# A change to a kernel

A Trainium2 kernel in raw Bass. Each change is traced through the code before it is run; then its result is given, and at the end why.

## The inputs

From the reference program:

~~~python
D_MODEL = 1024
BATCH = 1
SEQ = 2048
DEPTH = 1
HEAD_DIM = 64
N_Q_HEADS = 8
N_KV_HEADS = 2
GROUP = N_Q_HEADS // N_KV_HEADS
ATTN_WIDTH = N_Q_HEADS * HEAD_DIM
KV_WIDTH = N_KV_HEADS * HEAD_DIM
WINDOW = 128
BLOCK = 128
ROT_DIM = HEAD_DIM // 4
ROPE_THETA = 500000.0
CONV_WIDTH = D_MODEL - ATTN_WIDTH
CONV_K = 3
MIX_WIDTH = ATTN_WIDTH + CONV_WIDTH
IN_SPLITS = [ATTN_WIDTH, KV_WIDTH, KV_WIDTH, ATTN_WIDTH,
             CONV_WIDTH, CONV_WIDTH, CONV_WIDTH, CONV_WIDTH]
IN_WIDTH = sum(IN_SPLITS)
EPS = 1e-5
kernel_name = "hybrid_swa_sink_shortconv_block"
_drawn_inputs = setup_inputs
def setup_inputs(seed: int = 0) -> dict:
    key = jax.random.key(seed)
    ks = jax.random.split(key, 8)
    f32 = jnp.float32
    x = jax.random.normal(ks[0], (BATCH, SEQ, D_MODEL), f32)
    norm_g = 1.0 + 0.02 * jax.random.normal(ks[1], (D_MODEL,), f32)
    w_in = jax.random.normal(ks[2], (D_MODEL, IN_WIDTH), f32) * D_MODEL ** -0.5
    sinks = 0.5 * jax.random.normal(ks[3], (N_Q_HEADS,), f32)
    conv_w = jax.random.normal(ks[4], (CONV_K, CONV_WIDTH), f32) * CONV_K ** -0.5
    w_out = jax.random.normal(ks[5], (MIX_WIDTH, D_MODEL), f32) * MIX_WIDTH ** -0.5
    final_g = 1.0 + 0.02 * jax.random.normal(ks[6], (D_MODEL,), f32)
    return {"x": x, "norm_g": norm_g, "w_in": w_in, "sinks": sinks,
            "conv_w": conv_w, "w_out": w_out, "final_g": final_g}
def setup_inputs(seed=0):
    import zlib
    import numpy as np
    out = dict(_drawn_inputs(seed))
    spreads = {}
    factors = {'norm_g': 3.397, 'sinks': 64.0, 'final_g': 7.503}
    for name, (base, spread) in spreads.items():
        noise = np.random.default_rng([zlib.crc32(name.encode()), seed]).standard_normal(out[name].shape)
        drawn = base * np.exp(spread * noise) if base else spread * noise
        out[name] = __import__('jax').numpy.asarray(drawn.astype(out[name].dtype))
    for name, factor in factors.items():
        out[name] = (out[name] * factor).astype(out[name].dtype)
    return out
~~~

## The kernel

This version passes the check below. Parts that the changes do not touch are left out, as marked.

~~~python
from contextlib import ExitStack
import concourse.bass as bass
from concourse import mybir
ALU = mybir.AluOpType
ACT = mybir.ActivationFunctionType
F32 = mybir.dt.float32
F32R = mybir.dt.float32r
P = 128
D_MODEL = 1024
SEQ = 2048
HEAD_DIM = 64
N_Q_HEADS = 8
N_KV_HEADS = 2
GROUP = N_Q_HEADS // N_KV_HEADS
CONV_K = 3
ROT_DIM = HEAD_DIM // 4
EPS = 1e-5
SCALE = HEAD_DIM ** -0.5
MASKED = -3.0e38
T = 512
CHUNKS = SEQ // T
BLOCKS = T // P
KT = D_MODEL // P
PAIRS = N_Q_HEADS // 2
CONVS = 4
UNITS = N_KV_HEADS * BLOCKS
COL = {"Q": 0, "K": 4, "V": 5, "A": 6, "B": 10, "C": 14, "H": 18, "G": 22}
ITEMS = [("K", 0), ("V", 0), ("Q", 0), ("Q", 1),
         ("H", 0), ("C", 0), ("G", 0), ("B", 0),
         ("Q", 2), ("Q", 3),
         ("H", 1), ("C", 1), ("G", 1), ("B", 1),
         ("H", 2), ("C", 2), ("G", 2), ("B", 2),
         ("A", 0), ("A", 1),
         ("H", 3), ("C", 3), ("G", 3), ("B", 3),
         ("A", 2), ("A", 3)] + [("O", m) for m in range(KT)]
N = len(ITEMS)
N_IN = N - KT
RING3 = [j % 3 for j in range(N - 1)] + [1]
MADE = [i for i in ITEMS if i[0] in "BA"]
MIX_TILE = {i: (i[1] if i[0] == "A" else PAIRS + i[1]) for i in MADE}
GATES = [i for i in ITEMS if i[0] in "GA"]
ROPED = [i for i in ITEMS if i[0] in "KQ"]
KQV = [i for i in ITEMS if i[0] in "KQV"]
FROM_ACT = [i for i in ITEMS if i[0] in "KVQHGA"]
V_TURN = 3
HEAD = 10
QK_SLOT = [7 + 2 * u for u in range(UNITS)]
TURN_SLOT = [s + 2 for s in QK_SLOT]
PV_SLOT = [s + 3 for s in QK_SLOT]
SQUARE_SLOT = [14 + k for k in range(KT)]
SUM_SLOT, SPREAD_SLOT, COPY_SLOT = 23, 25, N_IN + 1
HIGH_SLOT = [N_IN] + [N_IN + k for k in range(KT - 1)]
LOW_SLOT = [s + 1 for s in HIGH_SLOT]
R_SUM_SLOT, R_SPREAD_SLOT = 2, 3
FINISH_SLOT = [4, 5, 5, 6, 6, 7, 8, 8]
STEPS_ROPE = 4
STEPS_CONV = 6
STEPS_H = 2
def at(c, per, k):
    return c * per + k
def primed(c, per, k):
    return c * per + per + k
def wait_alone(eng, sem, value, passed):
    eng.wait_ge(sem, value)
    eng.sem_inc(passed, 1)
def before(j):
    for back in (0, 1):
        for i in range(j - 1 if not back else N - 1, -1, -1):
            if RING3[i] == RING3[j]:
                return i, back
def hybrid_layer(nc, x_t, g_in_t, w_items, sinks, taps_t, g_fin_t, rope, out_t):
    with ExitStack() as ctx:
        def sb(name, shape, dt=F32):
            return ctx.enter_context(nc.sbuf_tensor(name, shape, dt))
        def ps(name, shape):
            return ctx.enter_context(nc.psum_tensor(name, shape, F32))
        def sem(name):
            return ctx.enter_context(nc.semaphore(name))
# ... lines 79 to 81 left out
        xn_lo = sb("xn_lo", [P, KT, T], F32R)
        mix_hi = sb("mix_hi", [P, KT, T], F32R)
        mix_lo = sb("mix_lo", [P, KT, T], F32R)
        x_next = sb("x_next", [P, KT, T])
# ... lines 86 to 96 left out
        attn = sb("attn", [P, PAIRS, T])
# ... lines 98 to 101 left out
        th = sb("th", [P, T])
        sq = sb("sq", [P, 2, T])
        acc = sb("acc", [P, T])
# ... lines 105 to 131 left out
        x_first = [sem(f"x_first{t}") for t in range(KT)]
# ... lines 133 to 152 left out
        tanh_done = sem("tanh_done")
# ... lines 154 to 156 left out
        one_made = sem("one_made")
        squared = sem("squared")
        w_lo = sem("w_lo")
        rope_step = sem("rope_step")
# ... lines 161 to 169 left out
        silu_done = sem("silu_done")
        gated = sem("gated")
        made = sem("made")
        mix_lo_done = sem("mix_lo_done")
        xn_lo_done = sem("xn_lo_done")
        h_added = sem("h_added")
        finished = sem("finished")
        added_up = sem("added_up")
        mean_done = sem("mean_done")
        last_finished = sem("last_finished")
        signs = sem("signs")
        consts_made = sem("consts_made")
        r_done = sem("r_done")
        rope_scaled = sem("rope_scaled")
        v_scaled = sem("v_scaled")
        h_scaled = sem("h_scaled")
        g_scaled = sem("g_scaled")
        y_scaled = sem("y_scaled")
        band_done = sem("band_done")
        pool_passed = sem("pool_passed")
        dve_passed = sem("dve_passed")
        def came(j):
            return RING3[:j + 1].count(RING3[j]), RING3.count(RING3[j])
        def released(j):
            kind, n = ITEMS[j]
            if kind == "O":
                return h_added, KT, n + 1
            if kind == "C":
                return conv_step, STEPS_CONV * CONVS, STEPS_CONV * n + 2
            if kind in "KVQHGA":
                return copied, len(FROM_ACT), FROM_ACT.index(ITEMS[j]) + 1
            return made, len(MADE), MADE.index(ITEMS[j]) + 1
        def norm_in(c):
            return 2 * c
        def norm_fin(c):
            return 2 * c + 3
        NORMS = 2 * CHUNKS
        def by_chunk(eng, slots):
            slots(0, range(HEAD), True)
            with eng.Fori(0, CHUNKS - 1) as c:
                slots(c, range(HEAD, N), False)
                slots(c + 1, range(HEAD), False)
            slots(CHUNKS - 1, range(HEAD, N), True)
        block = ctx.enter_context(nc.Block())
        @block.sync
        def _(sp):
            def load_x_first(k):
                sp.dma_start(x_next[:, k], x_t[0, :, k]).then_inc(x_first[k], 16)
            sp.dma_start(g_in[:, :], g_in_t).then_inc(g_in_sbuf, 16)
            load_x_first(0)
            def slots(c, these, edge):
                for j in these:
                    i, back = before(j)
                    count, per = came(j)
                    sp.wait_ge(w_lo, primed(c, N, i + 1 - N * back))
                    sp.dma_start(w_raw[:, RING3[j]], w_items[j]).then_inc(w_in_sbuf[RING3[j]], 16)
                    if j == 0 and these.start == 0 and edge:
                        for k in range(1, KT):
                            load_x_first(k)
                    if j == 1:
                        sp.wait_ge(rope_step, primed(c, STEPS_ROPE * len(ROPED), 0))
                        sp.dma_start(rope_t[:, :, :], rope[:, bass.ds(c, 1)].rearrange("p o a t -> p (o a) t"))\
                            .then_inc(rope_in, 16)
# ... lines 233 to 238 left out
        def _(pool):
# ... lines 240 to 250 left out
                               base=-1, pattern=[[1, 2 * P]], channel_multiplier=-1).then_inc(consts_made, 1)
            pool.wait_ge(consts_made, 6)
            pool.affine_select(out=band[:, :], in_=band[:, :], compare_op=ALU.is_ge, fill=MASKED,
                               base=P, pattern=[[-1, 2 * P]], channel_multiplier=1).then_inc(consts_made, 1)
            pool.memset(band_0[:, 0:P], MASKED).then_inc(consts_made, 1)
            pool.wait_ge(consts_made, 8)
            pool.tensor_copy(band_0[:, P:], band[:, P:]).then_inc(consts_made, 1)
            pool.sem_inc(band_done, 1)
            pool.dma_start(h[:, :, :], x_t[0]).then_inc(h_in_sbuf, 16)
            def inverse_norm(number):
                wait_alone(pool, mean_done, number, pool_passed)
                pool.tensor_tensor(r[:, :], mean[:, :], minus_half[:, :], ALU.pow).then_inc(r_done, 1)
            def was_copied(c, j):
                wait_alone(pool, copied, primed(c, len(FROM_ACT), FROM_ACT.index(ITEMS[j]) + 1), pool_passed)
            def times_r(tile, done):
                pool.tensor_tensor(tile, tile, r_all[:, :], ALU.mult).then_inc(done, 1)
            def scale_rope(c):
                wait_alone(pool, rope_in, at(c, 16, 16), pool_passed)
                wait_alone(pool, r_copied, at(c, 1, 1), pool_passed)
                pool.tensor_tensor(rope_t[:, :, :], rope_t[:, :, :],
                                   r_all[:, None, :].broadcast_to([P, 2, T]), ALU.mult)\
                    .then_inc(rope_scaled, 1)
            def scale_h(c, j):
                was_copied(c, j)
                times_r(by_r[:, :], h_scaled)
                wait_alone(pool, h_scaled, at(c, STEPS_H * CONVS, STEPS_H * ITEMS[j][1] + 1), pool_passed)
                times_r(by_r[:, :], h_scaled)
            def slots(c, these, edge):
                for s in these:
                    if s == 1:
                        if edge:
                            inverse_norm(1)
                        scale_rope(c)
                    if s >= 1:
                        kind, n = ITEMS[s - 1]
                        if kind == "V":
                            was_copied(c, s - 1)
                            times_r(kq_raw[:, 1], v_scaled)
                        elif kind == "H":
                            scale_h(c, s - 1)
                        elif kind in "GA":
                            was_copied(c, s - 1)
                            times_r(by_r[:, :], g_scaled)
                        elif kind == "C":
                            wait_alone(pool, conv_step, primed(c, STEPS_CONV * CONVS, STEPS_CONV * n + 5),
                                       pool_passed)
                            times_r(y[:, :], y_scaled)
                    if s == R_SUM_SLOT and not edge:
                        inverse_norm(norm_fin(c - 1))
                    if s == HEAD and not edge:
                        wait_alone(pool, xn_lo_done, at(c, KT, KT), pool_passed)
                        pool.dma_start(x_next[:, :, :], x_t[bass.ds(c + 1, 1)].rearrange("c p k t -> p (c k) t"))\
                            .then_inc(x_in, 16)
                    if s == TURN_SLOT[BLOCKS] and not edge:
                        wait_alone(pool, max_done, at(c, UNITS * GROUP, (BLOCKS + 1) * GROUP), pool_passed)
                        pool.tensor_copy(band_0[:, 0:P], band[:, 0:P]).then_inc(band_done, 1)
                    if s == SUM_SLOT and not edge:
                        inverse_norm(norm_in(c + 1))
                    if s == HEAD - 1 and not edge:
                        wait_alone(pool, finished, primed(c, KT, 0), pool_passed)
                        pool.dma_start(out_t[bass.ds(c - 1, 1)].rearrange("c p k t -> p (c k) t"), h[:, :, :])\
                            .then_inc(stored, 16)
                        wait_alone(pool, stored, at(c, 16, 0), pool_passed)
                        pool.dma_start(h[:, :, :], x_t[bass.ds(c, 1)].rearrange("c p k t -> p (c k) t"))\
                            .then_inc(h_in_sbuf, 16)
# ... lines 316 to 318 left out
            pool.wait_ge(stored, 16 * (CHUNKS - 1))
        @block.scalar
        def _(act):
            def split_w(c, j):
                count, per = came(j)
                act.wait_ge(w_in_sbuf[RING3[j]], at(c, 16 * per, 16 * count))
                act.wait_ge(proj_done, primed(c, N, j - 1))
                act.activation(w_split[:, j % 2, 0], w_raw[:, RING3[j]], ACT.Copy).then_inc(w_hi, 1)
            def square(number, k, src):
                if k >= 2:
                    act.wait_ge(added_up, (KT - 1) * (number - 1) + max(1, k - 2))
                elif not (isinstance(number, int) and number == 1):
                    act.wait_ge(added_up, (KT - 1) * (number - 1))
                act.activation(sq[:, k % 2], src[:, k], ACT.Square).then_inc(squared, 1)
            def x_high(c, k):
                act.activation(xn_hi[:, k], x_next[:, k], ACT.Copy, scale=g_in[:, k:k + 1])\
                    .then_inc(xn_hi_done, 1)
            def copy_r(number):
                act.wait_ge(spread, number)
                act.activation(r_all[:, :], ps_s[:, 1], ACT.Copy).then_inc(r_copied, 1)
            def copy_out(c, j):
                kind, n = ITEMS[j]
                if (kind, n) not in FROM_ACT:
                    return
                act.wait_ge(proj_done, primed(c, N, j + 1))
                if kind in "KVQ":
                    dst = kq_raw[:, KQV.index((kind, n)) % 2]
                    if (kind, n) == ("Q", 1):
                        act.wait_ge(v_turned, at(c, 1, 1))
                else:
                    dst = by_r[:, :]
                    if kind == "G":
                        act.wait_ge(conv_step, primed(c, STEPS_CONV * CONVS, STEPS_CONV * n + 2))
                    else:
                        gates = len([i for i in ITEMS[:j] if i in GATES])
                        act.wait_ge(silu_done, primed(c, len(GATES), gates))
                act.activation(dst, ps_proj[RING3[j]][:, :], ACT.Copy).then_inc(copied, 1)
            def tanh(c, j):
                act.wait_ge(g_scaled, at(c, len(GATES), GATES.index(ITEMS[j]) + 1))
                act.activation(th[:, :], by_r[:, :], ACT.Tanh, scale=0.5).then_inc(tanh_done, 1)
            def high_part(c, j):
                kind, n = ITEMS[j]
                if kind in "KQ":
                    i = ROPED.index((kind, n))
                    act.wait_ge(rope_step, primed(c, STEPS_ROPE * len(ROPED), STEPS_ROPE * (i + 1)))
                if kind == "K":
                    act.activation(k_st[:, :, 0:P], k_st[:, :, T:T + P].bitcast(F32), ACT.Copy)\
                        .then_inc(kept, 1)
                    act.wait_ge(kept, at(c, 2, 1))
                    for kv in range(N_KV_HEADS):
                        src = rot_a[kv * HEAD_DIM:(kv + 1) * HEAD_DIM, :]
                        for half in range(2):
                            ins = act.activation(k_st[half * HEAD_DIM:(half + 1) * HEAD_DIM, 2 * kv, P:],
                                                 src, ACT.Copy)
                    ins.then_inc(kq_hi, 1)
                elif kind == "Q":
                    act.activation(q_st[0:HEAD_DIM, 2 * n], rot_a[0:HEAD_DIM, :], ACT.Copy)
                    act.activation(q_st[HEAD_DIM:P, 2 * n + 1], rot_a[HEAD_DIM:P, :], ACT.Copy)\
                        .then_inc(kq_hi, 1)
                elif kind in "BA":
                    act.wait_ge(made, primed(c, len(MADE), MADE.index((kind, n)) + 1))
                    act.activation(mix_hi[:, MIX_TILE[kind, n]], y[:, :], ACT.Copy, scale=0.5)\
                        .then_inc(mix_hi_done, 1)
            def v_high(c):
                act.wait_ge(v_turned, at(c, 1, 1))
                act.activation(v_st[:, 0], v_st[:, BLOCKS].bitcast(F32), ACT.Copy).then_inc(kept, 1)
                act.wait_ge(kept, at(c, 2, 2))
                act.activation(v_st[:, 1:, :, 0, :],
                               ps_o[:, :].rearrange("p (b k d) -> p b k d", b=BLOCKS, k=N_KV_HEADS),
                               ACT.Copy).then_inc(v_hi, 1)
            def normalize(c, un):
                act.wait_ge(inv_done, at(c, UNITS, un + 1))
                for i in range(GROUP):
                    ins = act.activation(probs[:, i], probs[:, i], ACT.Copy, scale=inv[:, i:i + 1])
                ins.then_inc(p_ready, 1)
            def exps(c, un):
                for i in range(GROUP):
                    act.wait_ge(max_done, at(c, UNITS * GROUP, un * GROUP + i + 1))
                    act.activation(probs[:, i], probs[:, i], ACT.Exp, bias=neg_max[:, i:i + 1],
                                   scale=-1.0, accum_out=row_sum[:, i:i + 1])
                act.wait_ge(off_done, at(c, UNITS, un + 1))
                act.activation(sink_exp[:, :], sink_off[:, :], ACT.Exp).then_inc(exp_done, 1)
            def probs_high(c, un):
                for kb in range(2):
                    act.wait_ge(p_turned, at(c, 2 * UNITS, 2 * un + kb + 1))
                    act.activation(pt_hi[:, kb], ps_t[:, kb], ACT.Copy).then_inc(pt_hi_done, 1)
            def copy_o(c, un):
                g, b = divmod(un, BLOCKS)
                pair = slice(g * GROUP // 2, (g + 1) * GROUP // 2)
                o = ps_o[:, :].rearrange("p (i e q) -> p i e q", i=GROUP // 2, e=2)
                act.wait_ge(pv_done, at(c, UNITS, un + 1))
                act.activation(attn[HEAD_DIM:P, pair, b * P:(b + 1) * P], o[0:HEAD_DIM, :, 1], ACT.Copy)
                act.activation(attn[0:HEAD_DIM, pair, b * P:(b + 1) * P], o[HEAD_DIM:P, :, 0], ACT.Copy)\
                    .then_inc(o_copied, 1)
            act.sem_inc(copied, len(FROM_ACT))
            act.wait_ge(consts_made, 1)
            act.activation(ones[:, :], u_tail[:, 0, 0:1], ACT.Exp).then_inc(one_made, 1)
            act.wait_ge(g_in_sbuf, 16)
            for k in range(KT):
                act.wait_ge(x_first[k], 16)
                x_high(0, k)
                if k == 0:
                    split_w(0, 0)
                if k == KT - 2:
                    split_w(0, 1)
            for k in range(KT):
                square(1, k, x_next)
            def slots(c, these, edge):
                for s in these:
                    if s + 1 == N and not edge:
                        split_w(c + 1, 0)
                    elif s + 1 < N and s != N_IN and not (s == 0 and edge):
                        split_w(c, s + 1)
                    if s >= 2 and s != N_IN + 1:
                        high_part(c, s - 2)
                    if s >= 1:
                        copy_out(c, s - 1)
                    if s == N_IN:
                        tanh(c, s - 1)
                        high_part(c, s - 1)
                        split_w(c, s + 1)
                    if s == V_TURN:
                        v_high(c)
                    if s in TURN_SLOT:
                        probs_high(c, TURN_SLOT.index(s))
                    if s in PV_SLOT:
                        copy_o(c, PV_SLOT.index(s))
                    if s - 1 in QK_SLOT:
                        normalize(c, QK_SLOT.index(s - 1))
                    if s in QK_SLOT:
                        exps(c, QK_SLOT.index(s))
                    if s >= 1 and ITEMS[s - 1] in GATES and s != N_IN:
                        tanh(c, s - 1)
                    if s == 1 and edge:
                        copy_r(1)
                    if s == 0 and not edge:
                        act.wait_ge(h_added, primed(c, KT, 0))
                        square(norm_fin(c - 1), KT - 1, h)
                    if s > N_IN:
                        m = s - N_IN - 1
                        act.wait_ge(h_added, primed(c, KT, m + 1))
                        square(NORMS if edge else norm_fin(c), m, h)
                    if s in SQUARE_SLOT and not edge:
                        k = SQUARE_SLOT.index(s)
                        if k == 0:
                            act.wait_ge(x_in, at(c + 1, 16, 0))
                        square(norm_in(c + 1), k, x_next)
                    if s == COPY_SLOT and not edge:
                        copy_r(norm_in(c + 1))
                    for k in range(KT):
                        if s == HIGH_SLOT[k] and not edge:
                            x_high(c + 1, k)
            by_chunk(act, slots)
            act.wait_ge(h_added, primed(CHUNKS - 1, KT, KT))
            square(NORMS, KT - 1, h)
        @block.vector
        def _(dve):
            def split_w(c, j):
                dve.wait_ge(w_hi, at(c, N, j + 1))
                dve.tensor_tensor(w_split[:, j % 2, 1], w_raw[:, RING3[j]],
                                  w_split[:, j % 2, 0].bitcast(F32), ALU.subtract).then_inc(w_lo, 1)
            def add_up(number, k):
                dve.wait_ge(squared, KT * (number - 1) + k + 1)
                if k == 1:
                    dve.tensor_tensor(acc[:, :], sq[:, 0], sq[:, 1], ALU.add).then_inc(added_up, 1)
                elif k > 1:
                    dve.wait_ge(added_up, (KT - 1) * (number - 1) + k - 1)
                    dve.tensor_tensor(acc[:, :], acc[:, :], sq[:, k % 2], ALU.add).then_inc(added_up, 1)
            def mean_square(number):
                dve.wait_ge(summed, number)
                dve.tensor_scalar(mean[:, :], ps_s[:, 0, 0:BLOCKS], 1.0 / D_MODEL, EPS, ALU.mult, ALU.add)\
                    .then_inc(mean_done, 1)
            def x_low(c, k):
                dve.wait_ge(xn_hi_done, at(c, KT, k + 1))
                dve.scalar_tensor_tensor(xn_lo[:, k], x_next[:, k], g_in[:, k:k + 1],
                                         xn_hi[:, k].bitcast(F32), ALU.mult, ALU.subtract)\
                    .then_inc(xn_lo_done, 1)
            def rotate(c, j):
                kind, n = ITEMS[j]
                i = ROPED.index((kind, n))
                turn = KQV.index((kind, n)) % 2
                done = STEPS_ROPE * i
                per = STEPS_ROPE * len(ROPED)
                src = kq_raw[:, turn]
                if i == 0:
                    dve.wait_ge(rope_scaled, at(c, 1, 1))
                dve.wait_ge(copied, primed(c, len(FROM_ACT), FROM_ACT.index((kind, n)) + 1))
                dve.wait_ge(kq_lo, primed(c, len(ROPED), i))
                half = ROT_DIM // 2
                swap = [p ^ half if p < ROT_DIM else p for p in range(32)]
                dve.tensor_tensor(rot_a[:, :], src, rope_t[:, 0], ALU.mult).then_inc(rope_step, 1)
                dve.stream_shuffle(rot_b[:, :], src, swap).then_inc(rope_step, 1)
                dve.wait_ge(rope_step, primed(c, per, done + 2))
                dve.tensor_tensor(rot_b[:, :], rot_b[:, :], rope_t[:, 1], ALU.mult).then_inc(rope_step, 1)
                dve.wait_ge(rope_step, primed(c, per, done + 3))
                dve.tensor_tensor(rot_a[:, :], rot_a[:, :], rot_b[:, :], ALU.add).then_inc(rope_step, 1)
            def y_free(c, item):
                dve.wait_ge(mix_lo_done, primed(c, len(MADE), MADE.index(item)))
            def convolve(c, n):
                per, done = STEPS_CONV * CONVS, STEPS_CONV * n
                bank = ps_proj[RING3[ITEMS.index(("C", n))]]
                lag = CONV_K - 1
                dve.wait_ge(proj_done, primed(c, N, ITEMS.index(("C", n)) + 1))
                dve.wait_ge(h_scaled, at(c, STEPS_H * CONVS, STEPS_H * (n + 1)))
                dve.wait_ge(conv_step, primed(c, per, done))
                dve.tensor_copy(u[:, 0:lag], u_tail[:, n]).then_inc(conv_step, 1)
                dve.tensor_tensor(u[:, lag:], bank[:, :], by_r[:, :], ALU.mult).then_inc(conv_step, 1)
                dve.wait_ge(conv_step, primed(c, per, done + 2))
                y_free(c, ("B", n))
                dve.tensor_scalar(y[:, :], u[:, 0:T], taps[:, 0, n:n + 1], None, ALU.mult)\
                    .then_inc(conv_step, 1)
                for j in range(1, CONV_K):
                    dve.wait_ge(conv_step, primed(c, per, done + 2 + j))
                    dve.scalar_tensor_tensor(y[:, :], u[:, j:j + T], taps[:, j, n:n + 1], y[:, :],
                                             ALU.mult, ALU.add).then_inc(conv_step, 1)
                dve.tensor_copy(u_tail[:, n], u[:, T:T + lag]).then_inc(conv_step, 1)
            def gate(c, j):
                kind, n = ITEMS[j]
                i = GATES.index((kind, n))
                dve.wait_ge(tanh_done, at(c, len(GATES), i + 1))
                dve.scalar_tensor_tensor(th[:, :], th[:, :], 1.0, by_r[:, :],
                                         ALU.add, ALU.mult).then_inc(silu_done, 1)
                if kind == "A":
                    dve.wait_ge(o_added, primed(c, UNITS, BLOCKS * (n // (GROUP // 2) + 1)))
                    dve.wait_ge(silu_done, primed(c, len(GATES), i + 1))
                    y_free(c, (kind, n))
                    dve.tensor_tensor(y[:, :], th[:, :], attn[:, n], ALU.mult).then_inc(made, 1)
                else:
                    dve.wait_ge(y_scaled, at(c, CONVS, n + 1))
                    dve.wait_ge(silu_done, primed(c, len(GATES), i + 1))
                    dve.tensor_tensor(y[:, :], th[:, :], y[:, :], ALU.mult).then_inc(gated, 1)
            def times_b(c, j):
                n = ITEMS[j][1]
                dve.wait_ge(proj_done, primed(c, N, j + 1))
                dve.wait_ge(gated, at(c, CONVS, n + 1))
                dve.tensor_tensor(y[:, :], ps_proj[RING3[j]][:, :], y[:, :], ALU.mult).then_inc(made, 1)
            def add_h(c, m):
                if m == 0:
                    dve.wait_ge(h_in_sbuf, at(c, 16, 16))
                dve.wait_ge(proj_done, primed(c, N, N_IN + m + 1))
                dve.tensor_tensor(h[:, m], ps_proj[RING3[N_IN + m]][:, :], h[:, m], ALU.add)\
                    .then_inc(h_added, 1)
            def finish(k, done):
                dve.scalar_tensor_tensor(h[:, k], h[:, k], g_fin[:, k:k + 1], ps_t[:, 1], ALU.mult, ALU.mult)\
                    .then_inc(done, 1)
            def low_part(c, j):
                kind, n = ITEMS[j]
                lo, hi = slice(0, HEAD_DIM), slice(HEAD_DIM, P)
                if kind in "KQ":
                    dve.wait_ge(kq_hi, at(c, len(ROPED), ROPED.index((kind, n)) + 1))
                if kind == "K":
                    for kv, own in enumerate((lo, hi)):
# ... lines 571 to 573 left out
                    ins.then_inc(kq_lo, 1)
                elif kind == "Q":
                    dve.tensor_tensor(q_st[hi, 2 * n], rot_a[lo, :], q_st[lo, 2 * n].bitcast(F32),
                                      ALU.subtract)
                    dve.tensor_tensor(q_st[lo, 2 * n + 1], rot_a[hi, :], q_st[hi, 2 * n + 1].bitcast(F32),
                                      ALU.subtract).then_inc(kq_lo, 1)
                elif kind in "BA":
                    k = MIX_TILE[kind, n]
                    dve.wait_ge(mix_hi_done, at(c, len(MADE), MADE.index((kind, n)) + 1))
                    dve.scalar_tensor_tensor(mix_lo[:, k], y[:, :], 0.5, mix_hi[:, k].bitcast(F32),
                                             ALU.mult, ALU.subtract).then_inc(mix_lo_done, 1)
            def v_low(c):
                dve.wait_ge(v_hi, at(c, 1, 1))
                dve.tensor_tensor(v_st[:, 1:, :, 1, :],
                                  ps_o[:, :].rearrange("p (b k d) -> p b k d", b=BLOCKS, k=N_KV_HEADS),
                                  v_st[:, 1:, :, 0, :].bitcast(F32), ALU.subtract).then_inc(v_lo, 1)
            def maxima(c, un):
                g, b = divmod(un, BLOCKS)
                mask = band_0 if b == 0 else band
                if un == 0:
                    wait_alone(dve, band_done, primed(c, 1, 0), dve_passed)
                wait_alone(dve, qk_done, at(c, UNITS, un + 1), dve_passed)
                for i in range(GROUP):
                    head = g * GROUP + i
                    dve.tensor_tensor_reduce(
                        out=probs[:, i], in0=ps_s[:, i // 2, (i % 2) * 2 * P:(i % 2 + 1) * 2 * P],
                        in1=mask[:, :], scale=-SCALE, scalar=neg_sink[:, head:head + 1],
                        op0=ALU.add, op1=ALU.min, accum_out=neg_max[:, i:i + 1]).then_inc(max_done, 1)
                dve.wait_ge(max_done, at(c, UNITS * GROUP, (un + 1) * GROUP))
                dve.tensor_tensor(sink_off[:, :], neg_max[:, :], sink[:, g * GROUP:(g + 1) * GROUP],
                                  ALU.add).then_inc(off_done, 1)
            def denominators(c, un):
                dve.wait_ge(exp_done, at(c, UNITS, un + 1))
                dve.tensor_tensor(denom[:, :], row_sum[:, :], sink_exp[:, :], ALU.add)\
                    .then_inc(denom_done, 1)
                dve.wait_ge(denom_done, at(c, UNITS, un + 1))
                dve.reciprocal(inv[:, :], denom[:, :]).then_inc(inv_done, 1)
            def probs_low(c, un):
                for kb in range(2):
                    dve.wait_ge(pt_hi_done, at(c, 2 * UNITS, 2 * un + kb + 1))
                    dve.tensor_tensor(pt_lo[:, kb], ps_t[:, kb], pt_hi[:, kb].bitcast(F32),
                                      ALU.subtract).then_inc(pt_lo_done, 1)
            def add_o(c, un):
                g, b = divmod(un, BLOCKS)
                pair = slice(g * GROUP // 2, (g + 1) * GROUP // 2)
                o = ps_o[:, :].rearrange("p (i e q) -> p i e q", i=GROUP // 2, e=2)
                dve.wait_ge(o_copied, at(c, UNITS, un + 1))
                for e, half in enumerate((slice(0, HEAD_DIM), slice(HEAD_DIM, P))):
                    dst = attn[half, pair, b * P:(b + 1) * P]
                    ins = dve.tensor_tensor(dst, o[half, :, e], dst, ALU.add)
                ins.then_inc(o_added, 1)
            for primed_sem, per in ((w_lo, N), (rope_step, STEPS_ROPE * len(ROPED)),
                                    (conv_step, STEPS_CONV * CONVS), (finished, KT), (silu_done, len(GATES)),
                                    (made, len(MADE)), (o_added, UNITS), (h_added, KT),
                                    (kq_lo, len(ROPED)), (mix_lo_done, len(MADE))):
                dve.sem_inc(primed_sem, per)
            dve.memset(k_st[:, :, T:T + P].bitcast(F32), 0.0)
            dve.memset(v_st[:, BLOCKS].bitcast(F32), 0.0).then_inc(signs, 1)
            dve.wait_ge(g_in_sbuf, 16)
            x_low(0, 0)
            split_w(0, 0)
            for k in range(1, KT):
                x_low(0, k)
                if k == KT - 2:
                    split_w(0, 1)
            for k in range(1, KT):
                add_up(1, k)
            def slots(c, these, edge):
                for s in these:
                    if s + 1 == N and not edge:
                        split_w(c + 1, 0)
                    elif s + 1 < N and s != N_IN and not (s == 0 and edge):
                        split_w(c, s + 1)
                    if s == 1 and edge:
                        mean_square(1)
                        dve.wait_ge(consts_in, 48)
                        dve.tensor_scalar(neg_sink[:, :], sink[:, :], -1.0, None, ALU.mult).then_inc(signs, 1)
                        dve.wait_ge(signs, 2)
                    if s < 2 and not edge:
                        add_up(norm_fin(c - 1), KT - 2 + s)
                    if s == 0 and not edge:
                        add_h(c - 1, KT - 1)
                    if s > N_IN + 2:
                        add_up(NORMS if edge else norm_fin(c), s - N_IN - 2)
                    if s > N_IN:
                        add_h(c, s - N_IN - 1)
                    if s - 1 in SQUARE_SLOT[1:] and not edge:
                        add_up(norm_in(c + 1), SQUARE_SLOT.index(s - 1))
                    if s - 1 in QK_SLOT:
                        denominators(c, QK_SLOT.index(s - 1))
                    if s in TURN_SLOT:
                        probs_low(c, TURN_SLOT.index(s))
                    if s in QK_SLOT:
                        maxima(c, QK_SLOT.index(s))
                    if s in PV_SLOT:
                        add_o(c, PV_SLOT.index(s))
                    if s >= 2 and s != N_IN + 1:
                        low_part(c, s - 2)
                    if s >= 1:
                        kind, n = ITEMS[s - 1]
                        if kind in "KQ":
                            rotate(c, s - 1)
                        elif kind == "C":
                            convolve(c, n)
                        elif kind in "GA":
                            gate(c, s - 1)
                        elif kind == "B":
                            times_b(c, s - 1)
                    if s == N_IN:
                        low_part(c, s - 1)
                        split_w(c, s + 1)
                    if s == V_TURN:
                        v_low(c)
                    if s == R_SUM_SLOT and not edge:
                        mean_square(norm_fin(c - 1))
                    if s == SUM_SLOT and not edge:
                        mean_square(norm_in(c + 1))
                    for k in range(KT):
                        if s == FINISH_SLOT[k] and not edge:
                            if k == 0:
                                dve.wait_ge(spread, norm_fin(c - 1))
                            finish(k, finished)
                        if s == LOW_SLOT[k] and not edge:
                            x_low(c + 1, k)
# ... lines 698 to 705 left out
        def _(pe):
            def product(c, j, middle=None):
# ... lines 708 to 714 left out
                for a, k in enumerate(order):
# ... lines 716 to 719 left out
                    if kind == "O" and n == 0:
                        pe.wait_ge(mix_lo_done, primed(c, len(MADE), a + 1))
                    for b, (w, v) in enumerate(((0, hi), (0, lo), (1, hi))):
                        mm = pe.matmul(ps_proj[RING3[j]][:, :], w_split[:, j % 2, w, k], v[:, k],
                                       start=a == 0 and b == 0, stop=a == KT - 1 and b == 2)
                mm.then_inc(proj_done, 1)
            def turn_v(c):
                pe.wait_ge(v_scaled, at(c, 1, 1))
                pe.wait_ge(o_added, primed(c, UNITS, 0))
                for b in range(BLOCKS):
                    mm = pe.transpose(ps_o[:, b * P:(b + 1) * P], kq_raw[:, 1, b * P:(b + 1) * P], ident[:, :])
                mm.then_inc(v_turned, 1)
            def scores(c, un):
                g, b = divmod(un, BLOCKS)
                pe.wait_ge(kq_lo, primed(c, len(ROPED), 1 + (g + 1) * GROUP // 2))
                if un == 0:
                    pe.wait_ge(mean_done, at(c, 2, 1))
# ... lines 737 to 744 left out
            def turn_p(c, un):
                pe.wait_ge(p_ready, at(c, UNITS, un + 1))
                for kb in range(2):
                    if un == 0 and kb == 1:
                        pe.wait_ge(finished, primed(c, KT, 0))
                    for i in range(GROUP):
                        mm = pe.transpose(ps_t[:, kb, i * P:(i + 1) * P], probs[:, i, kb * P:(kb + 1) * P],
                                          ident[:, :])
                    mm.then_inc(p_turned, 1)
            def values(c, un):
# ... lines 755 to 765 left out
                mm.then_inc(pv_done, 1)
            def sums(number):
                last = isinstance(number, int) and number == NORMS
                if last:
                    pe.wait_ge(added_up, (KT - 1) * (number - 1) + KT - 2)
                    pe.wait_ge(squared, KT * number)
                else:
                    pe.wait_ge(added_up, (KT - 1) * number)
                parts = (acc, sq[:, (KT - 1) % 2]) if last else (acc,)
                for t in range(BLOCKS):
# ... lines 776 to 778 left out
                mm.then_inc(summed, 1)
            def spread_r(number, dst):
                pe.wait_ge(r_done, number)
                for t in range(BLOCKS):
                    mm = pe.transpose(dst[:, t * P:(t + 1) * P], r[:, t:t + 1].broadcast_to([P, P]), ident[:, :])
                mm.then_inc(spread, 1)
            pe.sem_inc(proj_done, N)
            pe.wait_ge(one_made, 1)
            def slots(c, these, edge):
                for s in these:
                    if s == 2 and edge:
                        pe.wait_ge(consts_made, 7)
                        spread_r(1, ps_s[:, 1])
                    if s == R_SUM_SLOT and not edge:
                        sums(norm_fin(c - 1))
                    if s == V_TURN:
                        turn_v(c)
                    if s in PV_SLOT:
                        values(c, PV_SLOT.index(s))
                    if s in TURN_SLOT:
                        turn_p(c, TURN_SLOT.index(s))
                    if s in QK_SLOT:
                        scores(c, QK_SLOT.index(s))
                    if s == SUM_SLOT and not edge:
                        sums(norm_in(c + 1))
                    if s == R_SPREAD_SLOT and not edge:
                        spread_r(norm_fin(c - 1), ps_t[:, 1])
                    if s == SPREAD_SLOT and not edge:
                        spread_r(norm_in(c + 1), ps_s[:, 1])
                    product(c, s, (lambda: sums(1)) if s == 1 and edge else None)
# ... lines 809 to 811 left out
def rope_tables():
    import numpy as np
    half = ROT_DIM // 2
    inv_freq = np.float32(500000.0) ** (-np.arange(0, ROT_DIM, 2, dtype=np.float32) / np.float32(ROT_DIM))
    ang = np.arange(SEQ, dtype=np.float32)[None, :] * inv_freq.astype(np.float32)[:, None]
    cos, sin = np.cos(ang.astype(np.float64)), np.sin(ang.astype(np.float64))
    table = np.zeros((2, HEAD_DIM, SEQ), np.float64)
    table[0] = 1.0
    table[0, :ROT_DIM] = np.concatenate([cos, cos])
    table[1, :ROT_DIM] = np.concatenate([-sin, sin])
    table = np.concatenate([table] * (P // HEAD_DIM), axis=1).reshape(2, P, CHUNKS, T)
    return np.ascontiguousarray(table.transpose(1, 2, 0, 3).astype(np.float32))
def kernel(**inputs):
# ... lines 825 to 828 left out
    def items(w):
        return w.reshape(KT, P, -1, P).transpose(2, 1, 0, 3)
    tiles = {"O": items(v["w_out"]), **{kind: items(v["w_in"])[col:] for kind, col in COL.items()}}
# ... lines 832 to 842 left out
    for name, a in laid_out.items():
        a = np.ascontiguousarray(a)
        arrays[f"in_{name}"] = a
        args.append(nc.dram_tensor(f"in_{name}", a.shape, mybir.dt.from_np(a.dtype), kind="ExternalInput").ap())
    args.append(nc.dram_tensor("out_0", (CHUNKS, P, KT, T), F32, kind="ExternalOutput").ap())
# ... lines 848 to 851 left out
~~~

## The check

Each version is built for the chip and then run in the instruction-level simulator with its race detector on. The run must end, and the outputs must be finite and agree with the reference within bounds. A version can fail by a data race, a semaphore race, a deadlock, NaN or inf, wrong values, a read of memory that it has not written, or a refusal by the build. The simulator fills memory that was never written with NaN and refuses most reads of bytes that still belong to an earlier tile.

## Change 1, to the kernel above

~~~diff
--- before.py
+++ after.py
@@ -31,8 +31,8 @@
          ("H", 1), ("C", 1), ("G", 1), ("B", 1),
          ("H", 2), ("C", 2), ("G", 2), ("B", 2),
          ("A", 0), ("A", 1),
-         ("H", 3), ("C", 3), ("G", 3), ("B", 3),
-         ("A", 2), ("A", 3)] + [("O", m) for m in range(KT)]
+         ("H", 3), ("C", 3), ("G", 3),
+         ("A", 2), ("A", 3), ("B", 3)] + [("O", m) for m in range(KT)]
 N = len(ITEMS)
 N_IN = N - KT
 RING3 = [j % 3 for j in range(N - 1)] + [1]
@@ -51,8 +51,8 @@
 SUM_SLOT, SPREAD_SLOT, COPY_SLOT = 23, 25, N_IN + 1
 HIGH_SLOT = [N_IN] + [N_IN + k for k in range(KT - 1)]
 LOW_SLOT = [s + 1 for s in HIGH_SLOT]
-R_SUM_SLOT, R_SPREAD_SLOT = 2, 3
-FINISH_SLOT = [4, 5, 5, 6, 6, 7, 8, 8]
+R_SUM_SLOT, R_SPREAD_SLOT = 2, 4
+FINISH_SLOT = [5, 5, 6, 6, 7, 7, 8, 8]
 STEPS_ROPE = 4
 STEPS_CONV = 6
 STEPS_H = 2
@@ -179,6 +179,7 @@
         last_finished = sem("last_finished")
         signs = sem("signs")
         consts_made = sem("consts_made")
+        squared_pool = sem("squared_pool")
         r_done = sem("r_done")
         rope_scaled = sem("rope_scaled")
         v_scaled = sem("v_scaled")
@@ -199,11 +200,14 @@
             if kind in "KVQHGA":
                 return copied, len(FROM_ACT), FROM_ACT.index(ITEMS[j]) + 1
             return made, len(MADE), MADE.index(ITEMS[j]) + 1
+        def made_in(item):
+            return acc if item in (("A", 2), ("A", 3)) else y
         def norm_in(c):
             return 2 * c
         def norm_fin(c):
             return 2 * c + 3
         NORMS = 2 * CHUNKS
+        BY_POOL = 4
         def by_chunk(eng, slots):
             slots(0, range(HEAD), True)
             with eng.Fori(0, CHUNKS - 1) as c:
@@ -257,6 +261,9 @@
             pool.tensor_copy(band_0[:, P:], band[:, P:]).then_inc(consts_made, 1)
             pool.sem_inc(band_done, 1)
             pool.dma_start(h[:, :, :], x_t[0]).then_inc(h_in_sbuf, 16)
+            for k in range(BY_POOL):
+                pool.wait_ge(x_first[k], 16)
+                pool.tensor_tensor(attn[:, k], x_next[:, k], x_next[:, k], ALU.mult).then_inc(squared_pool, 1)
             def inverse_norm(number):
                 wait_alone(pool, mean_done, number, pool_passed)
                 pool.tensor_tensor(r[:, :], mean[:, :], minus_half[:, :], ALU.pow).then_inc(r_done, 1)
@@ -325,9 +332,10 @@
                 act.wait_ge(proj_done, primed(c, N, j - 1))
                 act.activation(w_split[:, j % 2, 0], w_raw[:, RING3[j]], ACT.Copy).then_inc(w_hi, 1)
             def square(number, k, src):
-                if k >= 2:
+                first = isinstance(number, int) and number == 1
+                if k >= (BY_POOL + 2 if first else 2):
                     act.wait_ge(added_up, (KT - 1) * (number - 1) + max(1, k - 2))
-                elif not (isinstance(number, int) and number == 1):
+                elif not first:
                     act.wait_ge(added_up, (KT - 1) * (number - 1))
                 act.activation(sq[:, k % 2], src[:, k], ACT.Square).then_inc(squared, 1)
             def x_high(c, k):
@@ -377,7 +385,7 @@
                         .then_inc(kq_hi, 1)
                 elif kind in "BA":
                     act.wait_ge(made, primed(c, len(MADE), MADE.index((kind, n)) + 1))
-                    act.activation(mix_hi[:, MIX_TILE[kind, n]], y[:, :], ACT.Copy, scale=0.5)\
+                    act.activation(mix_hi[:, MIX_TILE[kind, n]], made_in((kind, n))[:, :], ACT.Copy, scale=0.5)\
                         .then_inc(mix_hi_done, 1)
             def v_high(c):
                 act.wait_ge(v_turned, at(c, 1, 1))
@@ -411,6 +419,7 @@
                 act.activation(attn[0:HEAD_DIM, pair, b * P:(b + 1) * P], o[HEAD_DIM:P, :, 0], ACT.Copy)\
                     .then_inc(o_copied, 1)
             act.sem_inc(copied, len(FROM_ACT))
+            act.sem_inc(squared, BY_POOL)
             act.wait_ge(consts_made, 1)
             act.activation(ones[:, :], u_tail[:, 0, 0:1], ACT.Exp).then_inc(one_made, 1)
             act.wait_ge(g_in_sbuf, 16)
@@ -421,7 +430,7 @@
                     split_w(0, 0)
                 if k == KT - 2:
                     split_w(0, 1)
-            for k in range(KT):
+            for k in range(BY_POOL, KT):
                 square(1, k, x_next)
             def slots(c, these, edge):
                 for s in these:
@@ -429,12 +438,11 @@
                         split_w(c + 1, 0)
                     elif s + 1 < N and s != N_IN and not (s == 0 and edge):
                         split_w(c, s + 1)
+                    if s >= 1:
+                        copy_out(c, s - 1)
                     if s >= 2 and s != N_IN + 1:
                         high_part(c, s - 2)
-                    if s >= 1:
-                        copy_out(c, s - 1)
                     if s == N_IN:
-                        tanh(c, s - 1)
                         high_part(c, s - 1)
                         split_w(c, s + 1)
                     if s == V_TURN:
@@ -447,7 +455,7 @@
                         normalize(c, QK_SLOT.index(s - 1))
                     if s in QK_SLOT:
                         exps(c, QK_SLOT.index(s))
-                    if s >= 1 and ITEMS[s - 1] in GATES and s != N_IN:
+                    if s >= 1 and ITEMS[s - 1] in GATES:
                         tanh(c, s - 1)
                     if s == 1 and edge:
                         copy_r(1)
@@ -478,12 +486,17 @@
                 dve.tensor_tensor(w_split[:, j % 2, 1], w_raw[:, RING3[j]],
                                   w_split[:, j % 2, 0].bitcast(F32), ALU.subtract).then_inc(w_lo, 1)
             def add_up(number, k):
-                dve.wait_ge(squared, KT * (number - 1) + k + 1)
+                first = isinstance(number, int) and number == 1
+                src = attn[:, k] if first and k < BY_POOL else sq[:, k % 2]
+                if first and k < BY_POOL:
+                    dve.wait_ge(squared_pool, k + 1)
+                else:
+                    dve.wait_ge(squared, KT * (number - 1) + k + 1)
                 if k == 1:
-                    dve.tensor_tensor(acc[:, :], sq[:, 0], sq[:, 1], ALU.add).then_inc(added_up, 1)
+                    dve.tensor_tensor(acc[:, :], attn[:, 0] if first else sq[:, 0], src, ALU.add).then_inc(added_up, 1)
                 elif k > 1:
                     dve.wait_ge(added_up, (KT - 1) * (number - 1) + k - 1)
-                    dve.tensor_tensor(acc[:, :], acc[:, :], sq[:, k % 2], ALU.add).then_inc(added_up, 1)
+                    dve.tensor_tensor(acc[:, :], acc[:, :], src, ALU.add).then_inc(added_up, 1)
             def mean_square(number):
                 dve.wait_ge(summed, number)
                 dve.tensor_scalar(mean[:, :], ps_s[:, 0, 0:BLOCKS], 1.0 / D_MODEL, EPS, ALU.mult, ALU.add)\
@@ -524,7 +537,7 @@
                 dve.tensor_copy(u[:, 0:lag], u_tail[:, n]).then_inc(conv_step, 1)
                 dve.tensor_tensor(u[:, lag:], bank[:, :], by_r[:, :], ALU.mult).then_inc(conv_step, 1)
                 dve.wait_ge(conv_step, primed(c, per, done + 2))
-                y_free(c, ("B", n))
+                y_free(c, ("A", 2) if n == CONVS - 1 else ("B", n))
                 dve.tensor_scalar(y[:, :], u[:, 0:T], taps[:, 0, n:n + 1], None, ALU.mult)\
                     .then_inc(conv_step, 1)
                 for j in range(1, CONV_K):
@@ -542,7 +555,7 @@
                     dve.wait_ge(o_added, primed(c, UNITS, BLOCKS * (n // (GROUP // 2) + 1)))
                     dve.wait_ge(silu_done, primed(c, len(GATES), i + 1))
                     y_free(c, (kind, n))
-                    dve.tensor_tensor(y[:, :], th[:, :], attn[:, n], ALU.mult).then_inc(made, 1)
+                    dve.tensor_tensor(made_in((kind, n))[:, :], th[:, :], attn[:, n], ALU.mult).then_inc(made, 1)
                 else:
                     dve.wait_ge(y_scaled, at(c, CONVS, n + 1))
                     dve.wait_ge(silu_done, primed(c, len(GATES), i + 1))
@@ -580,7 +593,7 @@
                 elif kind in "BA":
                     k = MIX_TILE[kind, n]
                     dve.wait_ge(mix_hi_done, at(c, len(MADE), MADE.index((kind, n)) + 1))
-                    dve.scalar_tensor_tensor(mix_lo[:, k], y[:, :], 0.5, mix_hi[:, k].bitcast(F32),
+                    dve.scalar_tensor_tensor(mix_lo[:, k], made_in((kind, n))[:, :], 0.5, mix_hi[:, k].bitcast(F32),
                                              ALU.mult, ALU.subtract).then_inc(mix_lo_done, 1)
             def v_low(c):
                 dve.wait_ge(v_hi, at(c, 1, 1))
@@ -634,9 +647,11 @@
             split_w(0, 0)
             for k in range(1, KT):
                 x_low(0, k)
+                if k == KT - 3:
+                    add_up(1, 1)
                 if k == KT - 2:
                     split_w(0, 1)
-            for k in range(1, KT):
+            for k in range(2, KT):
                 add_up(1, k)
             def slots(c, these, edge):
                 for s in these:
~~~

### Trace

1. The diff in order.
- ITEMS: B3 moves from index 23 to 25, so A2 is 23 and A3 is 24. MADE and the product order follow.
- R_SPREAD_SLOT 3→4; FINISH_SLOT starts at 5 (bank `ps_t[:, 1]`).
- New semaphore `squared_pool`, new `made_in` (acc for A2/A3), `BY_POOL = 4`.
- Pool: squares of x_next 0..3 into `attn`.
- ACT `square`: waits for number 1; `squared` primed by 4; loop from 4.
- ACT `high_part`: reads `made_in`. `copy_out` now comes before `high_part`; the special tanh at N_IN is gone.
- DVE `add_up`: sources for number 1; `add_up(1, 1)` moves earlier.
- DVE `convolve`: `y_free` of ("A", 2) for n = 3. `gate` and `low_part`: `made_in`.

2. Pool squares. Each waits `x_first[k] >= 16`, writes `attn[:, k]`, four tiles of [P, T], all F32 in SBUF, legal for Pool. DVE reads after `squared_pool >= k + 1`; k = 1 reads tiles 0 and 1 after count 2. The first ACT write to attn is `copy_o` in slot 10, after copies that depend on r, mean, sums and all seven add_ups. x_next is reloaded by Pool in slot 10, after `inverse_norm(1)` waited for the mean. Each byte has its writer and its release.

3. Counts of the first norm. `squared` starts at 4, and squares 4..7 bring it to 8; add_up(1, 4) waits 5. square 6 overwrites sq[0] after added_up 4, which is add_up k = 4, the reader of sq[0]. square 7 waits 5. add_up(1, 1) early waits only for Pool, whose preceding work needs nothing from DVE but the priming of `w_lo`, which DVE issues before it. No cycle there.

4. Slots of the final norm. Spread in PE slot 4, finish k = 0 in DVE slot 5 behind `spread`, the last two in slot 8; Pool's store in slot 9 and `turn_p` un = 0 in slot 9 wait `finished`. The previous use of ps_t was slot 23 of the chunk before. The order holds.

5. acc as a product tile. A2 writes acc in DVE slot 24. In the loop the sums of norm_in(c+1) read acc in PE slot 23, and DVE's `mean_square` in slot 23 waits `summed`. In the last chunk that norm is absent and the last reader was slot 2's sum, also awaited by `mean_square`. A3 waits `mix_lo_done` 6 of its chunk, which is A2's low part, itself behind A2's `mix_hi_done`. The next add_up into acc is slot 29; add_h(c, 0) before it waits for O0, whose matmuls wait for the mix_lo_done counts. Part of `product` is left out, but the printed wait shows this. acc is protected.

6. y and MADE. MADE is B0, B1, B2, A0, A1, A2, A3, B3. C3 in slot 22 waits mix_lo_done 5, through A1, whose low part is issued in slot 21. y then goes through C3, Pool, G3 and B3 with no other writer. In slot 26 ACT does A3 and then B3, and DVE does A3's low part, `times_b`, then B3's low part: the increments match MADE. Slot 27 skips index 25, so B3 is not done twice.

7. Does moving `copy_out` ahead lose a protection of kq_raw? Q0 overwrites buffer 0 in ACT slot 3; K's high part, which waits for K's rotation, is in slot 2. Q1 waits `v_turned`. Q2 (slot 9) and Q3 (slot 10) follow the high parts of slots 4 and 5. by_r for A3 waits silu_done 7, DVE's first op for A2, which needs only ACT's slot 24. Neither loss nor deadlock.

8. Who orders `th` between gates? tanh writes th on ACT; DVE's gate reads it twice: the op with `silu_done`, then the op with `gated` or `made`. No tanh waits `gated`; the protection was the high part's `made` wait ahead of it. A0 to A1: slot 20 has `high_part(A0)` before `tanh(A1)`. G2 to A0: slot 19 has `high_part(B2)`, and B2's `times_b` waited `gated`. A2 to A3: slot 25 has `high_part(A2)` first. These hold.

9. G3 to A2. Formerly B3 stood between, and its `made` wait preceded tanh(A2). Now ACT slot 24 runs split_w(25), `copy_out(A2)`, high_part of G3 (nothing), `copy_o(7)`, `tanh(A2)`. copy_out waits `proj_done` for index 23 and silu_done 6, the first G3 op. tanh waits g_scaled 7, Pool's multiply after `copied`. Is DVE's `y = th * y` for G3, the reader with `gated`, behind any of these?

10. In the loop, yes: Pool slot 23 runs `inverse_norm(norm_in(c + 1))`, waiting `mean_done`, which DVE issues after G3's gate in slot 23. The Trainium skill's ScalarE/VectorE queue description is strict FIFO, so that later completion covers the read, and Pool's multiply for A2 comes after that wait.

11. In the last chunk, `slots(CHUNKS - 1, range(HEAD, N), True)`, both `mean_square` and `inverse_norm` carry `not edge` and vanish. Remaining chains: proj_done for 23 needs DVE's split of slot 22; silu_done 6 precedes the reading op; copied and g_scaled come from those two; pv_done for un = 7 follows PE work fed by `probs_low`, which DVE issues before the gate in slot 23 (`values` is partly left out, but its printed position is before product 24). The weight load for 25 waits the w_lo of index 22, in slot 21. DVE instructions after the gate are split_w(25), add_o(7) and gate(A2); none is awaited by ACT before tanh(A2). So ACT's write of th and DVE's read of th for G3 have no semaphore between them. The read would probably finish earlier in time, since a copy and a Pool multiply intervene, but that is timing, not order.

12. Weighing. Spaces, counts and the acc and attn reuse hold. The one open place is th in the last chunk, where removing B3 from between G3 and A2 took away the `made` wait. The expected report is an unordered write by tanh(A2) against the read by G3's gate. A pass would require the detector to judge by actual times only, or an unseen wait in the partly left out PE code.

Verdict before the run: it fails with a data race (chance of passing: 21 in 100).

### Result

The version failed with a data race.

~~~text
RaceCondition: Single-core race (core 0)
WRITE(th) without proper synchronization with prior op READ(th) which is DVE instruction #1076, but this WRITE is only synchronized with DVE instructions through #1075.
Prior Instruction I-3126 : DVE TensorTensor wait:S[silu_done]>=38 out=[dt.float32@y_set:[[512, 128], [1, 512]]] in=[dt.float32@th_set:[[512, 128], [1, 512]], dt.float32@y_set:[[512, 128], [1, 512]]] op=AluOpType.mult  update:S[gated]++1
Current Instruction I-1750 : ACT Activation wait:S[g_scaled]>=31 out=[dt.float32@th_set:[[512, 128], [1, 512]]] in=[dt.float32@by_r_set:[[512, 128], [1, 512]], 0, 0.5, 0] func=ActivationFunctionType.Tanh  update:S[tanh_done]++1
~~~

## Trying a fix

Step 11 found it. Of 8 gates per chunk, the WRITE's `g_scaled>=31` is 24 + 7, ("A", 2) of chunk 3; the READ's `silu_done>=38` is 8 + 24 + 6, ("G", 3). `tanh` must wait that read's `gated`; other gate pairs keep a `made` wait.

~~~diff
--- before.py
+++ after.py
@@ -364,4 +364,6 @@
             def tanh(c, j):
                 act.wait_ge(g_scaled, at(c, len(GATES), GATES.index(ITEMS[j]) + 1))
+                if ITEMS[j] == ("A", 2):
+                    act.wait_ge(gated, at(c, CONVS, CONVS))
                 act.activation(th[:, :], by_r[:, :], ACT.Tanh, scale=0.5).then_inc(tanh_done, 1)
             def high_part(c, j):
~~~

`gated` is not primed and rises by `CONVS` a chunk, so `at(c, CONVS, CONVS)` counts G3's read in every chunk. DVE issues that read in slot 23 and needs for it only ACT work of slot 23 or earlier, so the wait in slot 24 closes no cycle. Later increments follow `times_b`, which itself waits for `gated`. The remaining risk is a second fault in the last slots, which the stopped run did not reach. Chance of passing: 88 in 100.

The patched version passed the check.

The pass confirms that G3's read of `th` had to be ordered before A2's Tanh; the patched version was not run on a chip. The patch cures the fault: one shared `th` needs this order. It gives up no part of the change. That the wait closes no cycle rests partly on the left-out lines of `product`; the pass bears it out. The same wait in `copy_out` for ("A", 2) would also serve, but would hold the copy too.

## Why change 1 failed

By the message, the write was synchronized with DVE only through #1075, and the read is #1076. Order after an earlier operation of the same gate is not enough; order after the read, or after a later DVE operation as in step 10, is. Before the change, `high_part` of B3 ran ahead of A2's Tanh, and its `made` wait followed `gated`.

On a chip (not run) the missing order is real, and the Trainium skill's architecture page calls unsynchronized concurrent access a hazard. The copy and Pool multiply likely leave the read time to finish, so harm is not settled.

The trace in hindsight. The trace's verdict was right. Step 11 decided it, with step 9 naming the lost `made` wait; both engines, the buffer and the last chunk match the message. Step 11 leaned on the partly left-out `values` for `pv_done`; the result settles that nothing there ordered the read. Step 10's order for the loop holds and fits a report that falls in the last chunk. Step 11's "probably finish earlier" stays a timing guess. The other reuses (`acc`, `y`, `attn`, `kq_raw`) draw no report in the patched version, which bears out steps 2 and 5 to 7. The trace named no second fault, and none showed.

To carry over. When a reordering of work items moves one whose wait stood between two uses of a shared buffer, find which semaphore covers the last reader, not an earlier op of the same step, and check the edge chunk where `not edge` work drops out.
